# A change to a kernel

A Trainium2 kernel in Tile. Each change is traced through the code before it is run; then its result is given, and at the end why.

## The inputs

From the reference program:

~~~python
D_MODEL = 1024
BATCH = 1
SEQ = 1024
DEPTH = 1
HEAD_DIM = 64
Q_BLOCK = 128
RMS_EPS = 1e-6
NEG_INF = -1e30
FORCE_SCORE = 1e9
N_BUCKETS = 32
BUCKET_EXACT = 16
BUCKET_MAX_DIST = 2048
A_HEADS = 4
A_CMP_LEN = 32
A_CMP_STRIDE = 16
A_PHI_HIDDEN = 128
A_SEL_BLOCK = 64
A_SEL_TOPK = 16
A_WINDOW = 512
B_GROUPS = ((128, 1), (512, 4), (2048, 16))
B_HEADS_PER_GROUP = 2
B_HEADS = B_HEADS_PER_GROUP * len(B_GROUPS)
C_HEADS = 4
D_HEADS = 4
D_Q_LORA = 256
D_KV_LORA = 128
D_NOPE = 64
D_ROPE = 32
D_VDIM = 64
ROPE_THETA = 10000.0
D_FF = 2816
FFN_CONV_WIDTH = 3
N_BRANCHES = 4
IN_SPLITS = (
    A_HEADS * HEAD_DIM,
    6 * HEAD_DIM,
    3 * A_HEADS,
    3 * B_HEADS * HEAD_DIM,
    3 * C_HEADS * HEAD_DIM,
    C_HEADS,
    D_Q_LORA,
    D_KV_LORA,
    D_ROPE,
)
D_IN = sum(IN_SPLITS)
A_OUT = A_HEADS * HEAD_DIM
B_OUT = B_HEADS_PER_GROUP * HEAD_DIM
C_OUT = C_HEADS * HEAD_DIM
D_OUT = D_HEADS * D_VDIM
kernel_name = 'hybrid_nsa_dilated_fox_mla_block'
~~~

The reference program's inputs, by name, type and shape:

~~~text
x: float32 [1, 1024, 1024]
rel_bias_table: float32 [32, 10]
norm_attn_pre: float32 [1, 1024]
norm_attn_post: float32 [1, 1024]
norm_ffn_pre: float32 [1, 1024]
norm_ffn_post: float32 [1, 1024]
w_in: float32 [1, 1024, 2992]
nsa_cmp_pos: float32 [1, 32, 64]
nsa_phi_k_w1: float32 [1, 2048, 128]
nsa_phi_k_w2: float32 [1, 128, 64]
nsa_phi_v_w1: float32 [1, 2048, 128]
nsa_phi_v_w2: float32 [1, 128, 64]
fox_forget_bias: float32 [1, 4]
mla_q_norm: float32 [1, 256]
mla_kv_norm: float32 [1, 128]
mla_w_uq: float32 [1, 256, 384]
mla_w_ukv: float32 [1, 128, 512]
w_branch_a: float32 [1, 256, 1024]
w_branch_b: float32 [1, 128, 1024]
w_branch_c: float32 [1, 256, 1024]
w_branch_d: float32 [1, 256, 1024]
w_merge_gate: float32 [1, 4, 1024, 1024]
w_o: float32 [1, 1024, 1024]
ffn_w_up: float32 [1, 1024, 5632]
ffn_conv_w: float32 [1, 3, 5632]
ffn_conv_b: float32 [1, 5632]
ffn_w_down: float32 [1, 2816, 1024]
~~~

## The kernel

This version passes the check below. Parts that the changes do not touch are left out, as marked.

~~~python
import math
from contextlib import ExitStack
import numpy as np
import concourse.bass as bass
from concourse import mybir
F32 = mybir.dt.float32
F32R = mybir.dt.float32r
BF16 = mybir.dt.bfloat16
AF = mybir.ActivationFunctionType
ALU = mybir.AluOpType
PSUM = bass.MemoryType.PSUM
DRAM = bass.MemoryType.DRAM
D = 1024
S = 1024
KT = 8
FF = 2816
NJ = FF // 128
EPS = 1e-6
NEG = -1e30
CLAMP = 1e20
# ... lines 21 to 26 stand in the diff
RLEN = 1920
def _buckets(dist):
    dist = np.maximum(dist, 0)
    d = np.maximum(dist, 1).astype(np.float64)
    large = 16 + np.floor(np.log(d / 16) / math.log(2048 / 16) * 16).astype(np.int64)
    return np.where(dist < 16, dist, np.minimum(large, 31))
def shape_constants():
    c = {}
    i = np.arange(RLEN)
    dist = np.where(i < 1280, 1023 - i, np.where(i < 1792, 4 * (255 - (i - 1280)), 16 * (63 - (i - 1792))))
    onehot = np.zeros((32, RLEN), np.float32)
    onehot[_buckets(dist), i] = 1.0
    c["onehot"] = onehot
    ok = np.zeros((ROWS, RLEN), bool)
# ... lines 41 to 45 left out
    inv = (np.float32(10000.0) ** (-np.arange(0, 32, 2, dtype=np.float32) / np.float32(32))).astype(np.float32)
    ang = np.arange(S, dtype=np.float32)[:, None] * inv[None, :]
    tm = lambda v: v.astype(np.float32).reshape(8, 128, 16).transpose(1, 0, 2)
    c["rot"] = np.ascontiguousarray(np.stack([tm(np.cos(ang)), tm(np.sin(ang))], 1))
    t = np.arange(S)
    cc = np.arange(64)
    okc = (16 * cc[None, :] + 31 <= t[:, None]) & (cc[None, :] < 63)
    c["cmpmask"] = np.ascontiguousarray(
        np.where(okc, 0.0, NEG).astype(np.float32).reshape(8, 128, 64).transpose(1, 0, 2))
    p = np.arange(128)
    tri = (p[:, None] <= p[None, :]).astype(np.float32)
    c["misc"] = np.concatenate([np.eye(128, dtype=np.float32), tri, np.ones((128, 128), np.float32)], 1)
# ... lines 58 to 64 left out
def body(tc, a, out):
    nc = tc.nc
    ctx = ExitStack()
    pool = lambda name, bufs=1, **kw: tc.tile_pool(name=name, bufs=bufs, **kw)
    A, V, G, T, SP = nc.scalar, nc.vector, nc.gpsimd, nc.tensor, nc.sync
    drp = ctx.enter_context(pool("drp", space=DRAM))
    rows_d = drp.tile([ROWS, RLEN], F32, name="rows_d")
    skew_d = [drp.tile([129 * 1281], F32, name=f"skew_d{i}") for i in range(6)]
# ... lines 73 to 88 stand in the diff
    ident, tri, ones = miscc[:, 0:128], miscc[:, 128:256], miscc[:, 256:384]
    def split_weights(hi, lo, raw, eng, scale):
        if scale == 1.0:
            A.copy(hi, raw)
            eng.tensor_tensor(lo, raw, hi.bitcast(F32), op=ALU.subtract)
        else:
            A.mul(hi, raw, scale)
            V.scalar_tensor_tensor(lo, raw, scale, hi.bitcast(F32), op0=ALU.mult, op1=ALU.subtract)
    def load_weights(src, shape, pool_=None, scale=1.0, eng=None):
        pool_ = pool_ or wp
        raw = wp.tile([128] + shape, F32, name="wraw", tag="wraw", bufs=2)
        SP.dma_start(raw, src)
        hi = pool_.tile([128] + shape, F32R, name="whi", tag="whi", bufs=2)
        lo = pool_.tile([128] + shape, F32R, name="wlo", tag="wlo", bufs=2)
        split_weights(hi, lo, raw, eng or V, scale)
        return hi, lo
    def gemm(ps, lhs, rhs, kts):
        n = len(kts)
        for ii, kt in enumerate(kts):
            lh, ll = lhs(kt)
            rh, rl = rhs(kt)
# ... lines 110 to 128 stand in the diff
        pss = c1.enter_context(pool("pss", bufs=2, space=PSUM))
        psf = c1.enter_context(pool("psf", bufs=1, space=PSUM))
        pst = c1.enter_context(pool("pst", bufs=2, space=PSUM))
        psv = c1.enter_context(pool("psv", bufs=1, space=PSUM))
        def bank(shape=(128, 512), dt=F32):
            return psd.tile(list(shape), dt, name="pd", tag="pd")
        def tile4(name, tag, shape=(128, S), dt=F32R):
            return ap.tile(list(shape), dt, name=name, tag=tag, bufs=BUFS[tag])
        def fill_tile(i):
            br, m = FILL[i]
            raw = ap.tile([128, KT, 128], F32, name="fraw", tag="fraw", bufs=1)
            SP.dma_start(raw, a["wg"][br, m])
            fh = ap.tile([128, KT, 128], F32R, name="fh", tag="fh", bufs=1)
            fl = ap.tile([128, KT, 128], F32R, name="fl", tag="fl", bufs=1)
            with tc.high_priority(offset=-LOW):
                split_weights(fh, fl, raw, G, 1.0)
                for hf in range(2):
                    ps = psf.tile([128, 512], F32, name="pf", tag="pf")
                    gemm(ps, lambda k: (fh[:, k], fl[:, k]), h_half(hf), range(KT))
                    t = ap.tile([128, 512], F32, name="ft", tag="ft", bufs=1)
                    A.activation(t, ps, AF.Tanh, scale=0.5)
                    A.dma_start(gate_d[i][:, 512 * hf:512 * hf + 512], t)
        fills = iter(range(len(FILL)))
        def fill():
# ... lines 153 to 193 stand in the diff
        for c in range(0, RLEN, 480):
            oh = ap.tile([32, 2, 480], F32, name="oh", tag="P", bufs=BUFS["P"])
            SP.dma_start(oh[:, 0], a["onehot"][:, c:c + 480])
            SP.dma_start(oh[0:ROWS, 1], a["rowmask"][:, c:c + 480])
            ps = bank()
            T.matmul(ps[0:ROWS, 0:480], tab, oh[:, 0], start=True, stop=True)
            rsb = ap.tile([ROWS, 480], F32, name="rsb", tag="P", bufs=BUFS["P"])
            V.tensor_tensor(rsb, ps[0:ROWS, 0:480], oh[0:ROWS, 1], op=ALU.add)
            A.dma_start(rows_d[:, c:c + 480], rsb)
        def skew(dst, row, c0, n, parts, pitch):
            A.dma_start(bass.AP(tensor=dst.tensor, offset=dst.offset, ap=[[pitch, parts], [1, n]]),
                         bass.AP(tensor=rows_d.tensor, offset=rows_d.offset + row * RLEN + c0, ap=[[0, parts], [1, n]]))
# ... lines 206 to 211 left out
        SP.dma_start(cmpmask, a["cmpmask"])
        dmf = ap.tile([128, 2, 384], F32, name="dmf", tag="bias", bufs=BUFS["bias"])
        SP.dma_start(dmf, a["diagmask"])
# ... lines 215 to 221 left out
        def toeplitz(row):
            t, src = bias_tile(), skew_d[row]
            SP.dma_start(t, bass.AP(tensor=src.tensor, offset=src.offset + 127, ap=[[1280, 128], [1, 1152]]))
            return t
        def project(src, scale=1.0):
            hi, lo = load_weights(src, [KT, 128], scale=scale, eng=G)
# ... lines 228 to 231 left out
        def cs(hf):
# ... lines 233 to 246 left out
        def q_pair(src, kind="n"):
            qs = [ap.tile([128, S], F32R, name="qs", tag="qs", bufs=BUFS["qs"]) for _ in range(2)]
# ... lines 249 to 252 left out
        def k_pair(src, kind="n", shared=False):
            ks = [ap.tile([128, S], F32R, name="ks", tag="ks", bufs=BUFS["ks"]) for _ in range(2)]
# ... lines 255 to 268 left out
        def v_pair(src, kind="n"):
            vt = ap.tile([128, S], F32, name="vt", tag="vt", bufs=BUFS["vt"])
            for hf, ps in project(src):
                A.copy(permuted(vt, hf, kind), psin(ps, kind))
            vs = ap.tile([128, 2, 8, 128], F32R, name="vs", tag="vs", bufs=BUFS["vs"])
            for hb in range(2):
                tp = pst.tile([128, 4, 2, 64], F32, name="vtp", tag="pt")
# ... lines 276 to 279 left out
                hi, lo = vs[:, :, 4 * hb:4 * hb + 4, 0:64], vs[:, :, 4 * hb:4 * hb + 4, 64:128]
# ... lines 281 to 283 left out
        def softmax_rows(chunks, clamp=BIG, stat=None, two=False):
            P = ap.tile([128, S], F32, name="P", tag="P", bufs=BUFS["P"])
            nm = ap.tile([128, 8], F32, name="nm", tag="nm", bufs=BUFS["nm"])
            prev, c0 = clamp, 0
            for i, (passes, n, bias) in enumerate(chunks):
                ps = pss.tile([128, 512], F32, name="ps", tag="ps")
# ... lines 290 to 296 left out
                V.tensor_tensor_reduce(P[:, c0:c0 + n], ps[:, 0:n], bias, -1.0, prev, ALU.add, ALU.min,
                                       accum_out=m)
# ... lines 299 to 303 left out
        def normalize(P, n, den, nm, gate=None, guard=False):
# ... lines 305 to 312 left out
        def pv(pvt, P2, blocks, first, last):
# ... lines 314 to 316 left out
            for bl in groups:
# ... lines 318 to 322 left out
                at = {x: i for i, x in enumerate(slots)}
                i0 = 1 if holes and at[holes[0]] == 0 else 0
                i1 = len(slots) - (1 if holes and i0 == 0 else 0)
                tp = pst.tile([128, 4, 128], F32, name="ptp", tag="pt")
# ... lines 327 to 329 left out
                th = ap.tile([128, 4, 128], F32R, name="th", tag="th", bufs=BUFS["th"])
                tl = ap.tile([128, 4, 128], F32R, name="tl", tag="tl", bufs=BUFS["tl"])
# ... lines 332 to 336 left out
                for b, (_, _, vs) in enumerate(bl):
# ... lines 338 to 345 left out
                    if la:
                        T.matmul(pvt, vs, ph, start=False, stop=True)
        def fold(dst, pvt, e):
            tmp = ap.tile([128, 256], F32, name="fo", tag="fo", bufs=BUFS["fo"])
            o_, s_ = slice(64 * e, 64 * e + 64), slice(64 - 64 * e, 128 - 64 * e)
            A.copy(tmp[o_], pvt[s_])
            V.tensor_tensor(dst, pvt[o_], tmp[o_], op=ALU.add)
        def new_pv():
            return psv.tile([128, 256], F32, name="pvt", tag="pv")
        def q_passes(qs, e, ks, kl, qb, k0, n):
            q = slice(128 * qb, 128 * qb + 128)
            r = slice(64 * e, 64 * e + 64)
            return [(qs[:, q], ks[:, k0:k0 + n], 0), (qs[r, q], kl[r, k0:k0 + n], 0)]
# ... lines 359 to 362 left out
            n1 = 256 if n - 256 <= 512 else 512
            return [(k0, n - n1), (k1 - n1, n1)]
        def causal_chunks(mk, qb, k0, k1, bias):
            o = 896 - 128 * qb
            return [(mk(qb, c, max(n, 256)), n, bias[:, o + c:o + c + n]) for c, n in cuts(k0, k1)]
        def causal_blocks(vs, k1):
            return [((128 * b, 128 * b), 128, vs[:, b]) for b in range(k1 - 1)] + [
                ((None, 128 * (k1 - 1)), 128, vs[:, k1 - 1])]
# ... lines 371 to 381 stand in the diff
            ss = ap.tile([128, 1], F32, name="lss", tag="lss", bufs=BUFS["lss"])
            A.activation(sq[:, 0:ncol], ps[:, c0:c0 + ncol], AF.Square, accum_out=ss)
            A.activation(ss, ss, AF.Sqrt, bias=epst[:, 0:1], scale=1.0 / dim)
            V.reciprocal(ss, ss)
            V.tensor_scalar(sq[:, 0:ncol], ps[:, c0:c0 + ncol], ss, None, op0=ALU.mult)
            bs = slice(128 * b, 128 * b + 128)
            tp = pst.tile([128, 2, 128], F32, name="ltp", tag="pt")
            for k in range(ncol // 128):
                T.transpose(tp[:, k], sq[:, 128 * k:128 * k + 128], ident)
                hi, lo = dst[k]
                g = latg[:, gcol + k:gcol + k + 1]
                A.activation(hi[:, bs], tp[:, k], AF.Copy, scale=g)
                V.scalar_tensor_tensor(lo[:, bs], tp[:, k], g, hi[:, bs].bitcast(F32), op0=ALU.mult, op1=ALU.subtract)
        latg = ap.tile([128, 3], F32, name="latg")
        SP.dma_start(latg, a["latg"])
        rot = ap.tile([128, 2, 8, 16], F32, name="rot")
        SP.dma_start(rot, a["rot"])
        def rotate(x, n):
            xv, (b0, nb, nh) = x, n
            c = rot[:, 0, b0:b0 + nb, None, :].to_broadcast([128, nb, nh, 16])
            s_ = rot[:, 1, b0:b0 + nb, None, :].to_broadcast([128, nb, nh, 16])
            x1, x2 = xv[:, :, :, 0:16], xv[:, :, :, 16:32]
            t = ap.tile([128, 4, 256], F32, name="rt", tag="P", bufs=BUFS["P"])
            tv = [t[:, i, 0:nb * nh * 16].rearrange("p (b h d) -> p b h d", b=nb, h=nh) for i in range(4)]
            V.tensor_tensor(tv[0], x1, c, op=ALU.mult)
            V.tensor_tensor(tv[1], x2, s_, op=ALU.mult)
            V.tensor_tensor(tv[2], x2, c, op=ALU.mult)
            V.tensor_tensor(tv[3], x1, s_, op=ALU.mult)
            V.tensor_tensor(x1, tv[0], tv[1], op=ALU.subtract)
# ... lines 411 to 422 stand in the diff
        V.tensor_scalar(gate, gate, 1.0, 0.5, op0=ALU.add, op1=ALU.mult)
        fb = ap.tile([128, 4], F32, name="fb")
        SP.dma_start(fb, a["fbias"])
        z = ap.tile([128, 8, 4], F32, name="z")
        V.tensor_tensor(z, sm[:, :, 44:48], fb[:, None, :].to_broadcast([128, 8, 4]), op=ALU.add)
        zn = ap.tile([128, 8, 4], F32, name="zn")
        A.activation(zn, z, AF.Abs)
        A.activation(zn, zn, AF.Exp, scale=-1.0)
        A.activation(zn, zn, AF.Ln, bias=1.0)
        V.tensor_scalar(z, z, 0.0, None, op0=ALU.min)
        V.tensor_tensor(z, z, zn, op=ALU.subtract)
        cum = ap.tile([128, 8, 4], F32, name="cum")
        zf = z.rearrange("p b h -> p (b h)")
        pt1 = pst.tile([128, 64], F32, name="cumps", tag="pt")
        T.matmul(pt1[:, 0:32], tri, zf, start=True, stop=True)
        T.matmul(pt1[:, 32:64], ones, zf, start=True, stop=True)
        tot = ap.tile([128, 8, 4], F32, name="tot")
        V.memset(tot[:, 0], 0.0)
        for b in range(1, 8):
            V.tensor_tensor(tot[:, b], pt1[:, 32 + 4 * b - 4:32 + 4 * b], tot[:, b - 1], op=ALU.add)
        V.tensor_tensor(cum.rearrange("p b h -> p (b h)"), pt1[:, 0:32], tot.rearrange("p b h -> p (b h)"), op=ALU.add)
# ... lines 444 to 447 left out
        for hf, ps in project(a["win"][0]):
# ... lines 449 to 456 left out
        w2 = ap.tile([128, 192], F32, name="w2")
# ... lines 458 to 470 left out
        V.tensor_tensor(u, hx, hx, op=ALU.mult)
        V.tensor_scalar(u, u, 0.044715, 1.0, op0=ALU.mult, op1=ALU.add)
        V.tensor_tensor(u, u, hx, op=ALU.mult)
        A.activation(u, u, AF.Tanh, scale=math.sqrt(2.0 / math.pi))
        V.scalar_tensor_tensor(u, u, 1.0, hx, op0=ALU.add, op1=ALU.mult)
        V.tensor_scalar(u, u, 0.5, None, op0=ALU.mult)
# ... lines 477 to 479 left out
        ps = bank()
# ... lines 481 to 483 left out
        ps = bank()
# ... lines 485 to 489 left out
        raw = wp.tile([128, 512], F32, name="wraw", tag="wraw", bufs=2)
# ... lines 491 to 501 left out
        for b in range(8):
            ps = bank((128, 256))
            bs = slice(128 * b, 128 * b + 128)
# ... lines 505 to 510 left out
        raw = wp.tile([128, 2, 384], F32, name="wraw", tag="wraw", bufs=2)
        SP.dma_start(raw, a["wuq"])
        A.copy(wq[0], raw)
        V.tensor_tensor(wq[1], raw, wq[0].bitcast(F32), op=ALU.subtract)
        qt = [tile4("qt", "kl" if i < 3 else "bias", (128, 2, 4, 96), F32) for i in range(4)]
        for b in range(8):
            ps = bank((128, 384))
            bs = slice(128 * b, 128 * b + 128)
# ... lines 519 to 528 left out
        for hb in range(2):
            tp = pst.tile([96, 512], F32, name="krp", tag="pt")
# ... lines 531 to 535 left out
        for pr in range(2):
            QD, KD = [], []
            for e in range(2):
                kd = [tile4("kd", "ks") for _ in range(2)]
                src = kn[pr][64 * e:64 * e + 64]
# ... lines 541 to 544 left out
                    tmp = tile4("kt", "P", (64, S), F32)
# ... lines 546 to 550 left out
                for hb in range(2):
                    tp = pst.tile([96, 512], F32, name="qtp", tag="pt")
# ... lines 553 to 559 left out
            ot = new_ot()
            for e in range(2):
# ... lines 562 to 565 left out
                for g in range(4):
                    pvt = new_pv()
                    P2 = []
                    for qb in (2 * g, 2 * g + 1):
                        P, n, den, nm = softmax_rows(causal_chunks(mk, qb, 0, 128 * qb + 128, causal))
# ... lines 571 to 575 left out
        ks, kl = k_pair(a["win"][1], shared=True)
        va = v_pair(a["win"][2])
        for pr in range(2):
            qs = q_pair(a["win"][3 + pr])
            ot = new_ot()
            for e in range(2):
# ... lines 582 to 584 left out
                for g in range(4):
# ... lines 586 to 588 left out
                    for qb in (2 * g, 2 * g + 1):
                        P, n, den, nm = softmax_rows(causal_chunks(mk, qb, 0, 128 * qb + 128, bias))
# ... lines 591 to 595 left out
                    for qb in (2 * g, 2 * g + 1):
# ... lines 597 to 599 left out
                        P, n, den, nm = softmax_rows(ch)
# ... lines 601 to 610 left out
                    for qb in (2 * g, 2 * g + 1):
                        P, n, den, nm = softmax_rows(
# ... lines 613 to 618 left out
        for pr in range(2):
            ks, kl = k_pair(a["win"][6 + 3 * pr])
            qs = q_pair(a["win"][5 + 3 * pr])
            vc = v_pair(a["win"][7 + 3 * pr])
            ot = new_ot()
            for e in range(2):
# ... lines 625 to 627 left out
                for hb in range(2):
                    tp = pst.tile([128, 4, 128], F32, name="ctp", tag="pt")
# ... lines 630 to 632 left out
                for g in range(4):
                    pvt = new_pv()
                    P2 = []
                    for qb in (2 * g, 2 * g + 1):
# ... lines 637 to 643 left out
                        P, n, den, nm = softmax_rows(ch)
# ... lines 645 to 651 left out
        ks, kl = k_pair(a["win"][12])
        qs = q_pair(a["win"][11])
        vb = v_pair(a["win"][13])
        ot0 = new_ot()
        for e in range(2):
            fill()
            bias = toeplitz(4 + e)
            for g in range(4):
# ... lines 660 to 662 left out
                for qb in (2 * g, 2 * g + 1):
                    P, n, den, nm = softmax_rows(causal_chunks(mk, qb, max(0, 128 * qb - 128), 128 * qb + 128, bias),
# ... lines 665 to 678 left out
        for e in range(2):
# ... lines 680 to 683 left out
            for s_ in range(4):
                p_, st = slice(64 * (s_ % 2), 64 * (s_ % 2) + 64), s_ // 2
# ... lines 686 to 689 left out
            for r4 in range(4):
                pvt = new_pv()
                P2 = []
                for st in range(2):
# ... lines 694 to 697 left out
                    P, n, den, nm = softmax_rows([(ps_, 512, bt[:, st])], stat=(st1[:, qb, e, 0:1], st1[:, qb, e, 1:2]),
# ... lines 699 to 703 left out
        for s_ in range(4):
            src = st1[64 * (s_ % 2):64 * (s_ % 2) + 64].rearrange("p (r t) e c -> p r t (e c)", r=4)
# ... lines 706 to 710 left out
        n0, d0, n1, d1 = st0[:, :, :, 0], st0[:, :, :, 1], st1n[:, :, :, 0], st1n[:, :, :, 1]
        mw = ap.tile([128, 4, 8, 2], F32, name="mw")
        V.tensor_tensor(mw[:, 0], n0, n1, op=ALU.min)
        V.tensor_tensor(mw[:, 1], mw[:, 0], n0, op=ALU.subtract)
        V.tensor_tensor(mw[:, 2], mw[:, 0], n1, op=ALU.subtract)
        A.activation(mw[:, 1:3], mw[:, 1:3], AF.Exp)
        V.tensor_tensor(mw[:, 0], mw[:, 1], d0, op=ALU.mult)
        V.tensor_tensor(mw[:, 3], mw[:, 2], d1, op=ALU.mult)
        V.tensor_tensor(mw[:, 0], mw[:, 0], mw[:, 3], op=ALU.add)
        V.reciprocal(mw[:, 0], mw[:, 0])
        V.tensor_tensor(mw[:, 1], mw[:, 1], mw[:, 0], op=ALU.mult)
        V.tensor_tensor(mw[:, 2], mw[:, 2], mw[:, 0], op=ALU.mult)
        wx = {}
        for i in (1, 2):
            wx[i] = tile4("wx", "P", (128, 8, 2, 64), F32)
            V.tensor_copy(wx[i], mw[:, i].unsqueeze(3).to_broadcast([128, 8, 2, 64]))
        for hb in range(2):
            for i in (1, 2):
                tp = pst.tile([128, 4, 128], F32, name="wtp", tag="pt")
                for b in range(4):
                    T.transpose(tp[:, b], wx[i][:, 4 * hb + b].rearrange("p e d -> p (e d)"), ident)
                tv = tp.rearrange("p b k -> p (b k)")
                if i == 1:
                    V.tensor_tensor(ot0[:, cs(hb)], ot0[:, cs(hb)], tv, op=ALU.mult)
                else:
                    V.tensor_tensor(permuted(ot1, hb, "u"), permuted(ot1, hb, "u"), psin(tv, "u"), op=ALU.mult)
# ... lines 737 to 745 stand in the diff
        for br, f0, nk in branches:
            for k in range(nk):
                raw = p2.tile([128, S], F32, name="oraw", tag="oraw", bufs=2)
                A.dma_start(raw, o_d[f0 + 128 * k:f0 + 128 * k + 128, :])
                oh = p2.tile([128, S], F32R, name=f"oh{br}{k}")
                ol = p2.tile([128, S], F32R, name=f"ol{br}{k}")
                split_weights(oh, ol, raw, V, 1.0)
                O[br, k] = oh, ol
        for m in range(KT):
            braw = p2.tile([128, 7, 128], F32, name="braw", tag="braw", bufs=1)
            SP.dma_start(braw, a["wbr"][m])
            bh = p2.tile([128, 7, 128], F32R, name="bh", tag="bh", bufs=1)
            bl = p2.tile([128, 7, 128], F32R, name="bl", tag="bl", bufs=1)
            split_weights(bh, bl, braw, V, 1.0)
            for bi, (br, f0, nk) in enumerate(branches):
                kt0 = f0 // 128
                early = (br, m) in FILL
                if not early:
                    gh, gl = load_weights(a["wg"][br, m], [KT, 128])
                for hf in range(2):
                    c = slice(512 * hf, 512 * hf + 512)
                    t = p2.tile([128, 512], F32, name="tg", tag="tg", bufs=4)
                    if early:
                        SP.dma_start(t, gate_d[FILL.index((br, m))][:, c])
                    else:
                        pg = psg.tile([128, 512], F32, name="pg", tag="pg")
                        gemm(pg, lambda k: (gh[:, k], gl[:, k]), h_half(hf), range(KT))
                        A.activation(t, pg, AF.Tanh, scale=0.5)
                    pb = psg.tile([128, 512], F32, name="pb", tag="pb")
# ... lines 775 to 846 stand in the diff
            def up(j, s, hf):
                if (j, s) not in wts:
# ... lines 849 to 857 stand in the diff
                if hf == 0:
                    cr = p4.tile([128, 2], F32, name="cr", tag="cr", bufs=8)
                    V.tensor_copy(cr, ps[:, 510:512])
                    carry[j, s] = cr
                else:
                    cr = carry[j, s]
                    V.scalar_tensor_tensor(o[:, 0:2], cr, w[:, 0:1], o[:, 0:2], op0=ALU.mult, op1=ALU.add)
                    V.scalar_tensor_tensor(o[:, 0:1], cr[:, 1:2], w[:, 1:2], o[:, 0:1], op0=ALU.mult, op1=ALU.add)
                conv[s] = o
                if s == 1:
                    A.activation(conv[0], conv[0], AF.Silu)
                    V.tensor_tensor(act[j][hf], conv[0], conv[1], op=ALU.mult)
            for js in [(0, 1)] + [(j,) for j in range(2, NJ)]:
                for hf in range(2):
# ... lines 872 to 928 stand in the diff
    pair = lambda base, p: rg((base + 128 * p, base + 128 * p + 128))
    tiles = [rg((256, 384)), rg((384, 448), (512, 576)), rg((448, 512), (576, 640)), pair(0, 0), pair(0, 1)]
    for p in range(2):
        tiles += [pair(1804, p), pair(2060, p), pair(2316, p)]
# ... lines 933 to 942 stand in the diff
    r["cpos"] = np.concatenate([pos, pos], 0)
    w1 = [f(n).reshape(32, 64, 128).transpose(1, 0, 2) for n in ("nsa_phi_k_w1", "nsa_phi_v_w1")]
    r["phi_w1"] = np.concatenate(w1, 0)
    r["phi_w2"] = np.concatenate([f("nsa_phi_k_w2"), f("nsa_phi_k_w2"), f("nsa_phi_v_w2")], 1)
    r["wuq"] = ktile(f("mla_w_uq"))
    ukv = f("mla_w_ukv").reshape(128, 4, 2, 64)
    r["wukv"] = np.concatenate([ukv[:, :, 0].reshape(128, 256), ukv[:, :, 1].reshape(128, 256)], 1)
    mt = lambda w: np.stack([ktile(w[:, 128 * m:128 * m + 128]) for m in range(w.shape[1] // 128)])
# ... lines 951 to 962 stand in the diff
    import concourse.bacc as bacc
    import concourse.tile as tile
    from concourse.bass_utils import run_bass_kernel_spmd
    nc = bacc.Bacc("TRN2", target_bir_lowering=False, num_devices=1, dynamic_dma_scratch_size=1024)
    arrays = layouts(inputs)
    aps = {k: nc.dram_tensor("in_" + k, v.shape, mybir.dt.from_np(v.dtype), kind="ExternalInput").ap()
           for k, v in arrays.items()}
    out = nc.dram_tensor("out_0", (D, S), F32, kind="ExternalOutput").ap()
# ... lines 971 to 974 stand in the diff
~~~

## The check

Each version is built for the chip and then run in the instruction-level simulator with its race detector on. The run must end, and the outputs must be finite and agree with the reference within bounds. A version can fail by a data race, a semaphore race, a deadlock, NaN or inf, wrong values, a read of memory that it has not written, or a refusal by the build. The simulator fills memory that was never written with NaN and refuses most reads of bytes that still belong to an earlier tile. Tile gives a tile its slot at its first write; tiles of one tag take their slots in the order in which the code first writes them, while other ready work may be reordered; a deadlock over slots is found when the kernel is built.

## Change 1, to the kernel above

~~~diff
--- before.py
+++ after.py
@@ -21,6 +21,7 @@
 BIG = 3.0e38
 ROWS = 10
 NFILL = 12
+TM = 432
 FILL = [(br, m) for br in (1, 2) for m in range(8)][:NFILL]
 LOW = 10 ** 6
 BUFS = dict(qs=4, ks=4, kl=3, vs=2, vt=1, P=4, th=2, tl=2, bias=2, ot=2, fo=2, nm=8, lsq=1, lss=4, y=8, hh=8)
@@ -73,16 +74,14 @@
     skew1_d = [drp.tile([65 * 516], F32, name=f"skew1_d{i}") for i in range(2)]
     skew2_d = [drp.tile([65 * 129], F32, name=f"skew2_d{i}") for i in range(2)]
     o_d = drp.tile([896, S], F32, name="o_d")
-    x1_d = drp.tile([D, S], F32, name="x1_d")
+    x1_d = drp.tile([S, D], F32, name="x1_d")
     st_d = drp.tile([S, 4], F32, name="st_d")
     gate_d = [drp.tile([128, S], F32, name=f"gate_d{i}") for i in range(len(FILL))]
     cp = ctx.enter_context(pool("const"))
     wp = ctx.enter_context(pool("wp"))
     hp = ctx.enter_context(pool("hp"))
-    HB = 2 * KT * 2
-    def half_tile(name, dt=F32R):
-        return hp.tile([128, 512], dt, name=name, tag="h", bufs=HB)
-    gains = cp.tile([128, 4, KT], F32, name="gains")
+    def big_tile(name, dt=F32R):
+        return hp.tile([128, KT, 512], dt, name=name, tag="h", bufs=4)
     epst = cp.tile([128, 1], F32, name="epst")
     V.memset(epst, EPS)
     miscc = cp.tile([128, 384], F32, name="miscc")
@@ -110,19 +109,25 @@
             T.matmul(ps, lh, rh, start=ii == 0, stop=False)
             T.matmul(ps, lh, rl, start=False, stop=False)
             T.matmul(ps, ll, rh, start=False, stop=ii == n - 1)
-    def column_sums(ps, terms):
-        for b in range(4):
-            for i, t in enumerate(terms):
-                T.matmul(ps[:, b:b + 1], t[:, 128 * b:128 * b + 128], ones[:, 0:1],
-                         start=i == 0, stop=i == len(terms) - 1)
-    def rstd_rows(ps, small, sums, dim):
-        A.activation(small, sums, AF.Sqrt, bias=epst[:, 0:1], scale=1.0 / dim)
-        V.reciprocal(small, small)
-        for b in range(4):
-            T.transpose(ps[:, 128 * b:128 * b + 128], small[:, b:b + 1].to_broadcast([128, 128]), ident)
-    H = [[None] * KT for _ in range(2)]
+    def row_rstd(rs, sums):
+        A.activation(rs, sums, AF.Sqrt, bias=epst[:, 0:1], scale=1.0 / D)
+        V.reciprocal(rs, rs)
+    def gain_rows(i, pool_, **kw):
+        g = pool_.tile([128, D], F32, name="grow", **kw)
+        SP.dma_start(g, bass.AP(tensor=a["gains"].tensor, offset=a["gains"].offset + i * D, ap=[[0, 128], [1, D]]))
+        return g
+    def to_features(src, psp, tag, dst, b):
+        hi, lo = dst
+        c = slice(128 * b, 128 * b + 128)
+        for kh in range(0, KT, 4):
+            tp = psp.tile([128, 4, 128], F32, name="tp", tag=tag)
+            for k in range(4):
+                T.transpose(tp[:, k], src[:, 128 * (kh + k):128 * (kh + k) + 128], ident)
+            A.copy(hi[:, kh:kh + 4, c], tp)
+            V.tensor_tensor(lo[:, kh:kh + 4, c], tp, hi[:, kh:kh + 4, c].bitcast(F32), op=ALU.subtract)
+    H = [(big_tile(f"hh{hf}"), big_tile(f"hl{hf}")) for hf in range(2)]
     def h_half(hf):
-        return lambda kt: H[hf][kt]
+        return lambda kt: (H[hf][0][:, kt], H[hf][1][:, kt])
     with ExitStack() as c1:
         ap = c1.enter_context(pool("attn"))
         psd = c1.enter_context(pool("psd", bufs=2, space=PSUM))
@@ -153,41 +158,41 @@
             i = next(fills, None)
             if i is not None:
                 fill_tile(i)
-        def weights_256(src):
-            hi = ap.tile([128, KT, 256], F32R, name="w2hi", tag="vs", bufs=2)
-            lo = ap.tile([128, KT, 256], F32R, name="w2lo", tag="vs", bufs=2)
-            for k in range(0, KT, 4):
-                raw = wp.tile([128, 4, 256], F32, name="wraw", tag="wraw", bufs=2)
-                SP.dma_start(raw, src[:, k:k + 4])
-                split_weights(hi[:, k:k + 4], lo[:, k:k + 4], raw, G, 1.0)
-            return hi, lo
-        xs = [[tile4(f"x{hf}{k}", "qs" if hf == 0 else "ks", (128, 2, 512), F32) for k in range(KT // 2)] for hf in range(2)]
-        def load_x(hf):
-            for k in range(KT // 2):
-                SP.dma_start(xs[hf][k], a["xT"][256 * k:256 * k + 256, 512 * hf:512 * hf + 512].rearrange(
-                    "(k p) t -> p k t", p=128))
-        load_x(0)
+        def weights_tm(src):
+            w = {}
+            big = [ap.tile([128, 4, TM], F32R, name="w4", tag="vs", bufs=BUFS["vs"]) for _ in range(2)]
+            for i in range(4):
+                raw = wp.tile([128, 2, TM], F32, name="wraw", tag="wraw", bufs=2)
+                SP.dma_start(raw, src[:, 2 * i:2 * i + 2])
+                if i < 2:
+                    hi, lo = big[0][:, 2 * i:2 * i + 2], big[1][:, 2 * i:2 * i + 2]
+                else:
+                    hi, lo = [tile4("w2", "bias" if i == 2 else "ot", (128, 2, TM)) for _ in range(2)]
+                split_weights(hi, lo, raw, G, 1.0)
+                for k in range(2):
+                    w[2 * i + k] = hi[:, k], lo[:, k]
+                if i % 2 == 0 and i < 4:
+                    load_x()
+            return w
+        xs = []
+        def load_x():
+            b = len(xs)
+            x = tile4(f"x{b}", "qs" if b < 4 else "ks", (128, S), F32)
+            SP.dma_start(x, a["x"][128 * b:128 * b + 128, :])
+            xs.append(x)
+        load_x()
         SP.dma_start(miscc, a["misc"])
-        SP.dma_start(gains, a["gains"])
-        wkvm = weights_256(a["wkvm"])
-        load_x(1)
-        for hf in range(2):
-            sqs = []
-            for k in range(KT // 2):
-                sq = tile4("sq0", "P", (128, 2, 512), F32)
-                A.activation(sq, xs[hf][k], AF.Square)
-                sqs += [sq[:, 0], sq[:, 1]]
-            pss_ = bank()
-            column_sums(pss_, sqs)
-            psr = bank()
-            rstd_rows(psr, ap.tile([128, 4], F32, name="rs0", tag="rs0", bufs=2), pss_[:, 0:4], D)
-            for k in range(KT):
-                ht = ap.tile([128, 512], F32, name="ht", tag="th" if k % 2 else "tl", bufs=2)
-                V.scalar_tensor_tensor(ht, xs[hf][k // 2][:, k % 2], gains[:, 0, k:k + 1], psr, op0=ALU.mult, op1=ALU.mult)
-                hi, lo = half_tile(f"hh{hf}{k}"), half_tile(f"hl{hf}{k}")
-                A.copy(hi, ht)
-                (G if k % 3 == 1 else V).tensor_tensor(lo, ht, hi.bitcast(F32), op=ALU.subtract)
-                H[hf][k] = hi, lo
+        g0 = gain_rows(0, ap, tag="vt", bufs=BUFS["vt"])
+        wtm = weights_tm(a["wtm"])
+        while len(xs) < 8:
+            load_x()
+        for b in range(8):
+            hn = tile4("hn", "P", (128, S), F32)
+            rs = ap.tile([128, 2], F32, name="rs0", tag="rs0", bufs=2)
+            A.activation(hn, xs[b], AF.Square, accum_out=rs[:, 0:1])
+            row_rstd(rs[:, 1:2], rs[:, 0:1])
+            V.scalar_tensor_tensor(hn, xs[b], rs[:, 1:2], g0, op0=ALU.mult, op1=ALU.mult)
+            to_features(hn, pst, "pt", H[b // 4], b % 4)
         fill()
         tab = ap.tile([32, ROWS], F32, name="tab")
         SP.dma_start(tab, a["tab"])
@@ -371,11 +376,10 @@
         def new_ot():
             return ap.tile([128, S], F32, name="ot", tag="ot", bufs=BUFS["ot"])
         def project_tm(w):
-            hi, lo = w
             for b in range(8):
-                ps = bank((128, 256))
+                ps = bank((128, TM))
                 bs = slice(128 * (b % 4), 128 * (b % 4) + 128)
-                gemm(ps, lambda kt: (H[b // 4][kt][0][:, bs], H[b // 4][kt][1][:, bs]), lambda kt: (hi[:, kt], lo[:, kt]), range(KT))
+                gemm(ps, lambda kt: (H[b // 4][0][:, kt, bs], H[b // 4][1][:, kt, bs]), lambda kt: w[kt], range(KT))
                 yield b, ps
         def normed_latent(ps, c0, ncol, b, dim, dst, gcol):
             sq = ap.tile([128, 256], F32, name="lsq", tag="lsq", bufs=BUFS["lsq"])
@@ -411,12 +415,11 @@
             V.tensor_tensor(x2, tv[2], tv[3], op=ALU.add)
         kvn = (tile4("kvnhi", "kl"), tile4("kvnlo", "kl"))
         sm = ap.tile([128, 8, 48], F32, name="sm")
-        for b, ps in project_tm(wkvm):
+        qn = [(tile4("qnhi", "qs"), tile4("qnlo", "qs")) for _ in range(2)]
+        for b, ps in project_tm(wtm):
             V.tensor_copy(sm[:, b], ps[:, 128:176])
             normed_latent(ps, 0, 128, b, 128, [kvn], 2)
-        qn = [(tile4("qnhi", "qs"), tile4("qnlo", "qs")) for _ in range(2)]
-        for b, ps in project_tm(weights_256(a["wqlat"])):
-            normed_latent(ps, 0, 256, b, 256, qn, 0)
+            normed_latent(ps, 176, 256, b, 256, qn, 0)
         fill()
         gate = ap.tile([128, 8, 12], F32, name="gate")
         A.activation(gate, sm[:, :, 32:44], AF.Tanh, scale=0.5)
@@ -737,9 +740,8 @@
                     o0 = psin(ot0[:, cs(hb)], "u")
                     V.tensor_tensor(o0, o0, permuted(ot1, hb, "u"), op=ALU.add)
         A.dma_start(o_d[256:384, :], ot0)
-    cm = ExitStack()
-    mp = cm.enter_context(pool("mp"))
-    merged = [mp.tile([128, S], F32, name=f"mg{m}") for m in range(KT)]
+    hq = ctx.enter_context(pool("hq"))
+    merged = [hq.tile([128, KT, 512], F32, name=f"mg{hf}", tag="g", bufs=2) for hf in range(2)]
     with pool("p2") as p2, pool("psg", bufs=4, space=PSUM) as psg:
         branches = ((3, 640, 2), (0, 0, 2), (2, 384, 2), (1, 256, 1))
         O = {}
@@ -775,72 +777,59 @@
                     gemm(pb, lambda k: (bh[:, kt0 + k], bl[:, kt0 + k]),
                          lambda k: (O[br, k][0][:, c], O[br, k][1][:, c]), range(nk))
                     if bi == 0:
-                        V.scalar_tensor_tensor(merged[m][:, c], t, 1.0, pb, op0=ALU.add, op1=ALU.mult)
+                        V.scalar_tensor_tensor(merged[hf][:, m], t, 1.0, pb, op0=ALU.add, op1=ALU.mult)
                     else:
                         V.scalar_tensor_tensor(t, t, 1.0, pb, op0=ALU.add, op1=ALU.mult)
-                        G.tensor_tensor(merged[m][:, c], merged[m][:, c], t, op=ALU.add)
-    H2 = [[None] * KT for _ in range(2)]
-    with pool("p3") as p3, pool("psk", bufs=4, space=PSUM) as psk:
-        M = [[None] * KT for _ in range(2)]
+                        G.tensor_tensor(merged[hf][:, m], merged[hf][:, m], t, op=ALU.add)
+    H2 = [None, None]
+    with pool("p3") as p3, pool("psk", bufs=2, space=PSUM) as psk:
+        M = []
         for hf in range(2):
+            mh, ml = big_tile(f"mh{hf}"), big_tile(f"ml{hf}")
             for k in range(KT):
-                mh, ml = half_tile(f"mh{hf}{k}"), half_tile(f"ml{hf}{k}")
-                src = merged[k][:, 512 * hf:512 * hf + 512]
-                A.mul(mh, src, 0.5)
-                V.scalar_tensor_tensor(ml, src, 0.5, mh.bitcast(F32), op0=ALU.mult, op1=ALU.subtract)
-                M[hf][k] = mh, ml
-        def t3(name, tag, bufs):
-            return p3.tile([128, 512], F32, name=name, tag=tag, bufs=bufs)
-        def rows_of(terms):
-            sums = psk.tile([128, 4], F32, name="cs", tag="cs", bufs=1)
-            column_sums(sums, terms)
-            ps = psk.tile([128, 512], F32, name="rr", tag="rr", bufs=2)
-            rstd_rows(ps, p3.tile([128, 4], F32, name="rs", tag="rs", bufs=2), sums, D)
-            return ps
-        class Squares:
-            def __init__(self, keep):
-                self.keep, self.terms = keep, []
-            def add(self, y, eng):
-                sq = t3("sq", "sq", 10)
-                A.activation(sq, y, AF.Square)
-                if self.keep or not self.terms:
-                    self.terms.append(sq)
-                else:
-                    eng.tensor_tensor(self.terms[0], self.terms[0], sq, op=ALU.add)
-        for hf in range(2):
-            c = slice(512 * hf, 512 * hf + 512)
-            ys = []
-            sq = Squares(hf == 1)
-            for m in range(KT):
-                wh, wl = load_weights(a["wo"][m], [KT, 128])
-                ps = psk.tile([128, 512], F32, name="pk", tag="pk")
-                gemm(ps, lambda k: (wh[:, k], wl[:, k]), lambda k: M[hf][k], range(KT))
-                y = t3("y", "y", 16)
-                V.tensor_copy(y, ps)
-                sq.add(ps, G)
-                ys.append(y)
-            rb = rows_of(sq.terms)
-            sq = Squares(hf == 1)
-            for m in range(KT):
-                xt = t3("xt", "xt", 8)
-                SP.dma_start(xt, a["xT"][128 * m:128 * m + 128, c])
-                V.scalar_tensor_tensor(ys[m], ys[m], gains[:, 1, m:m + 1], rb, op0=ALU.mult, op1=ALU.mult)
-                (G if m % 2 == 0 else V).tensor_tensor(ys[m], ys[m], xt, op=ALU.add)
-                A.dma_start(x1_d[128 * m:128 * m + 128, c], ys[m])
-                sq.add(ys[m], G)
-            rb = rows_of(sq.terms)
-            for m in range(KT):
-                t = t3("ht", "xt", 8)
-                V.scalar_tensor_tensor(t, ys[m], gains[:, 2, m:m + 1], rb, op0=ALU.mult, op1=ALU.mult)
-                hi, lo = half_tile(f"h2h{hf}{m}"), half_tile(f"h2l{hf}{m}")
-                A.copy(hi, t)
-                (G if m % 2 == 1 else V).tensor_tensor(lo, t, hi.bitcast(F32), op=ALU.subtract)
-                H2[hf][m] = hi, lo
-    cm.close()
+                A.mul(mh[:, k], merged[hf][:, k], 0.5)
+                V.scalar_tensor_tensor(ml[:, k], merged[hf][:, k], 0.5, mh[:, k].bitcast(F32),
+                                       op0=ALU.mult, op1=ALU.subtract)
+            M.append((mh, ml))
+        wo = []
+        for k in range(KT):
+            hi, lo = p3.tile([128, D], F32R, name=f"woh{k}"), p3.tile([128, D], F32R, name=f"wol{k}")
+            raw = wp.tile([128, D], F32, name="wraw", tag="wraw", bufs=2)
+            SP.dma_start(raw, a["wo"][128 * k:128 * k + 128, :])
+            split_weights(hi, lo, raw, G, 1.0)
+            wo.append((hi, lo))
+        g1, g2 = gain_rows(1, p3), gain_rows(2, p3)
+        for b in range(8):
+            hf = b // 4
+            c = slice(128 * (b % 4), 128 * (b % 4) + 128)
+            if b % 4 == 0:
+                H2[hf] = tuple(hq.tile([128, KT, 512], F32R, name="h2a", tag="g", bufs=2) if hf == 0 else big_tile("h2b")
+                               for _ in range(2))
+            x = p3.tile([128, D], F32, name="xt", tag="xt", bufs=3)
+            SP.dma_start(x, a["x"][128 * b:128 * b + 128, :])
+            ps = psk.tile([128, D], F32, name="pk", tag="pk", bufs=2)
+            for n in range(2):
+                w = slice(512 * n, 512 * n + 512)
+                gemm(ps[:, w], lambda k: (M[hf][0][:, k, c], M[hf][1][:, k, c]),
+                     lambda k: (wo[k][0][:, w], wo[k][1][:, w]), range(KT))
+            y = p3.tile([128, D], F32, name="y", tag="y", bufs=3)
+            rs = p3.tile([128, 4], F32, name="rs", tag="rs", bufs=4)
+            A.activation(y, ps, AF.Square, accum_out=rs[:, 0:1])
+            row_rstd(rs[:, 1:2], rs[:, 0:1])
+            V.scalar_tensor_tensor(y, ps, rs[:, 1:2], g1, op0=ALU.mult, op1=ALU.mult)
+            (V if b == 7 else G).tensor_tensor(x, y, x, op=ALU.add)
+            A.dma_start(x1_d[128 * b:128 * b + 128, :], x)
+            A.activation(y, x, AF.Square, accum_out=rs[:, 2:3])
+            row_rstd(rs[:, 3:4], rs[:, 2:3])
+            V.scalar_tensor_tensor(y, x, rs[:, 3:4], g2, op0=ALU.mult, op1=ALU.mult)
+            to_features(y, psk, "tp", H2[hf], b % 4)
     with pool("p4") as p4:
         cw = p4.tile([128, 2 * NJ, 4], F32, name="cw")
         SP.dma_start(cw, a["convw"])
-        act = [[p4.tile([128, 512], F32, name=f"act{j}{hf}") for hf in range(2)] for j in range(NJ)]
+        g3 = gain_rows(3, p4)
+        spare = [big_tile(f"act{hf}", F32) for hf in range(2)]
+        act = [[spare[hf][:, j] if j < KT else p4.tile([128, 512], F32, name=f"act{j}{hf}") for hf in range(2)]
+               for j in range(NJ)]
         wpools = [wp, p4]
         with pool("psu", bufs=4, space=PSUM) as psu:
             conv, wts, carry = {}, {}, {}
@@ -849,9 +838,9 @@
                     wts[j, s] = load_weights(a["wup"][2 * j + s], [KT, 128], pool_=wpools[j % 2])
                 wh, wl = wts[j, s]
                 ps = psu.tile([128, 512], F32, name="pu", tag="pu")
-                gemm(ps, lambda k: (wh[:, k], wl[:, k]), lambda k: H2[hf][k], range(KT))
+                gemm(ps, lambda k: (wh[:, k], wl[:, k]), lambda k: (H2[hf][0][:, k], H2[hf][1][:, k]), range(KT))
                 w = cw[:, 2 * j + s]
-                o = p4.tile([128, 512], F32, name="cv", tag="cv", bufs=5)
+                o = p4.tile([128, 512], F32, name="cv", tag="cv", bufs=4)
                 A.activation(o, ps, AF.Identity, bias=w[:, 3:4], scale=w[:, 2:3])
                 V.scalar_tensor_tensor(o[:, 1:512], ps[:, 0:511], w[:, 1:2], o[:, 1:512], op0=ALU.mult, op1=ALU.add)
                 V.scalar_tensor_tensor(o[:, 2:512], ps[:, 0:510], w[:, 0:1], o[:, 2:512], op0=ALU.mult, op1=ALU.add)
@@ -872,57 +861,73 @@
                     for j in js:
                         up(j, 0, hf)
                         up(j, 1, hf)
-        with pool("psn", bufs=8, space=PSUM) as psn:
+        with pool("psn", bufs=4, space=PSUM) as psn:
+            n0 = 0
             for hf in range(2):
-                c = slice(512 * hf, 512 * hf + 512)
-                ys = []
-                terms = []
-                for mg in range(2):
-                    ps = [psn.tile([128, 512], F32, name="pk", tag="pk") for _ in range(4)]
-                    for k2 in range(NJ // 2):
-                        wh, wl = load_weights(a["wdn"][mg, k2], [2, 512], pool_=wpools[k2 % 2])
-                        for b in range(2):
-                            src = act[2 * k2 + b][hf]
-                            ah = p4.tile([128, 512], F32R, name="ah", tag="cv", bufs=5)
-                            al = p4.tile([128, 512], F32R, name="al", tag="cv", bufs=5)
-                            A.copy(ah, src)
-                            V.tensor_tensor(al, src, ah.bitcast(F32), op=ALU.subtract)
-                            st, sp = k2 + b == 0, k2 == NJ // 2 - 1 and b == 1
-                            for m in range(4):
-                                w = slice(128 * m, 128 * m + 128)
-                                T.matmul(ps[m], wh[:, b, w], ah, start=st, stop=False)
-                                T.matmul(ps[m], wh[:, b, w], al, start=False, stop=False)
-                                T.matmul(ps[m], wl[:, b, w], ah, start=False, stop=sp)
-                    for m in range(4):
-                        y = half_tile("y", F32)
-                        V.tensor_copy(y, ps[m])
-                        sq = half_tile("sq", F32)
-                        A.activation(sq, ps[m], AF.Square)
-                        if hf == 1 or not terms:
-                            terms.append(sq)
-                        else:
-                            G.tensor_tensor(terms[0], terms[0], sq, op=ALU.add)
-                        ys.append(y)
-                sums = psn.tile([128, 4], F32, name="cs", tag="pk")
-                column_sums(sums, terms)
-                rb = psn.tile([128, 512], F32, name="rsp", tag="pk")
-                rstd_rows(rb, p4.tile([128, 4], F32, name="rs", tag="rs", bufs=2), sums, D)
-                for m in range(KT):
-                    xt = half_tile("xt", F32)
-                    SP.dma_start(xt, x1_d[128 * m:128 * m + 128, c])
-                    V.scalar_tensor_tensor(ys[m], ys[m], gains[:, 3, m:m + 1], rb, op0=ALU.mult, op1=ALU.mult)
-                    (G if m % 3 == 1 else V).tensor_tensor(ys[m], ys[m], xt, op=ALU.add)
-                    (A if m % 2 else SP).dma_start(out[128 * m:128 * m + 128, c], ys[m])
+                ps = [psn.tile([128, D], F32, name="pk", tag="pk") for _ in range(4)]
+                xt = [None] * 4
+                def part(js, b, n):
+                    c, w = slice(128 * b, 128 * b + 128), slice(512 * n, 512 * n + 512)
+                    for j, (wh, wl), (ah, al) in js:
+                        st, sp = j == 0, j == NJ - 1
+                        T.matmul(ps[b][:, w], ah[:, c], wh[:, w], start=st, stop=False)
+                        T.matmul(ps[b][:, w], ah[:, c], wl[:, w], start=False, stop=False)
+                        T.matmul(ps[b][:, w], al[:, c], wh[:, w], start=False, stop=sp)
+                last = 2 if hf == 0 else 4
+                tail = []
+                for j in range(NJ):
+                    if j % 4 == 0:
+                        at = hq.tile([128, KT, 512], F32R, name="at", tag="g", bufs=2)
+                    if hf == 1 and j == NJ - last:
+                        wl4 = big_tile("wl4", F32R), big_tile("wl4", F32R)
+                    raw = wp.tile([128, D], F32, name="wraw", tag="wraw", bufs=2)
+                    SP.dma_start(raw, a["wdn"][128 * j:128 * j + 128, :])
+                    if hf == 1 and j >= NJ - last:
+                        i = j - (NJ - last)
+                        wh, wl = [t.rearrange("p k t -> p (k t)")[:, D * i:D * i + D] for t in wl4]
+                    else:
+                        wh, wl = [wpools[j % 2].tile([128, D], F32R, name=n, tag=n, bufs=2) for n in ("whi", "wlo")]
+                    split_weights(wh, wl, raw, V, 1.0)
+                    ah, al = at[:, 2 * (j % 4)], at[:, 2 * (j % 4) + 1]
+                    A.copy(ah, act[j][hf])
+                    V.tensor_tensor(al, act[j][hf], ah.bitcast(F32), op=ALU.subtract)
+                    e = (j, (wh, wl), (ah, al))
+                    if j < NJ - last:
+                        for b in range(4):
+                            for n in range(2):
+                                part([e], b, n)
+                    else:
+                        tail.append(e)
+                for b in range(4):
+                    t = 512 * hf + 128 * b
+                    x = p4.tile([128, D], F32, name="xt", tag="xt", bufs=2)
+                    SP.dma_start(x, x1_d[t:t + 128, :])
+                    for n in range(2):
+                        part(tail, b, n)
+                    y = p4.tile([128, D], F32, name="y", tag="y", bufs=2)
+                    rs = p4.tile([128, 4], F32, name="rs", tag="rs", bufs=4)
+                    for n in range(2):
+                        w = slice(512 * n, 512 * n + 512)
+                        A.activation(y[:, w], ps[b][:, w], AF.Square, accum_out=rs[:, n:n + 1])
+                    V.tensor_tensor(rs[:, 2:3], rs[:, 0:1], rs[:, 1:2], op=ALU.add)
+                    row_rstd(rs[:, 3:4], rs[:, 2:3])
+                    for n in range(2):
+                        w = slice(512 * n, 512 * n + 512)
+                        V.scalar_tensor_tensor(y[:, w], ps[b][:, w], rs[:, 3:4], g3[:, w], op0=ALU.mult, op1=ALU.mult)
+                    for n in range(2):
+                        w = slice(512 * n, 512 * n + 512)
+                        (G if n else V).tensor_tensor(y[:, w], y[:, w], x[:, w], op=ALU.add)
+                        (SP if n else A).dma_start(out[t:t + 128, w], y[:, w])
     ctx.close()
 def layouts(i):
     f = lambda n: np.ascontiguousarray(np.asarray(i[n])[0])
     r = {}
-    r["xT"] = np.ascontiguousarray(np.asarray(i["x"])[0].T)
+    r["x"] = np.ascontiguousarray(np.asarray(i["x"])[0])
     tab = np.asarray(i["rel_bias_table"])
     r["tab"] = tab
     vec = lambda v: np.ascontiguousarray(v.reshape(-1, 128).T)
     r["gains"] = np.ascontiguousarray(np.stack(
-        [vec(f(n)) for n in ("norm_attn_pre", "norm_attn_post", "norm_ffn_pre", "norm_ffn_post")], 1))
+        [f(n) for n in ("norm_attn_pre", "norm_attn_post", "norm_ffn_pre", "norm_ffn_post")]))
     win = f("w_in")
     ktile = lambda w: np.ascontiguousarray(w.reshape(-1, 128, w.shape[1]).transpose(1, 0, 2))
     rg = lambda *ab: np.concatenate([np.arange(x, y) for x, y in ab])
@@ -933,10 +938,7 @@
     for g in range(3):
         tiles += [pair(652, g), pair(1036, g), pair(1420, g)]
     r["win"] = np.stack([ktile(win[:, c]) for c in tiles])
-    kvm = np.zeros((D, 256), win.dtype)
-    kvm[:, :176] = win[:, rg((2832, 2992), (640, 652), (2572, 2576))]
-    r["wkvm"] = ktile(kvm)
-    r["wqlat"] = ktile(win[:, 2576:2832])
+    r["wtm"] = ktile(win[:, rg((2832, 2992), (640, 652), (2572, 2576), (2576, 2832))])
     r["latg"] = np.concatenate([vec(f("mla_q_norm")), vec(f("mla_kv_norm"))], 1)
     r["fbias"] = np.ascontiguousarray(np.broadcast_to(f("fox_forget_bias"), (128, 4)))
     pos = f("nsa_cmp_pos").T
@@ -951,12 +953,12 @@
     wg = f("w_merge_gate")
     r["wg"] = np.stack([mt(wg[b]) for b in range(4)])
     r["wbr"] = mt(np.concatenate([f("w_branch_" + b) for b in "abcd"], 0))
-    r["wo"] = mt(f("w_o"))
+    r["wo"] = f("w_o")
     up = mt(f("ffn_w_up"))
     r["wup"] = np.ascontiguousarray(up.reshape(2, NJ, 128, KT, 128).transpose(1, 0, 2, 3, 4)).reshape(2 * NJ, 128, KT, 128)
     cw = np.concatenate([f("ffn_conv_w"), f("ffn_conv_b")[None]], 0)
     r["convw"] = np.ascontiguousarray(cw.reshape(4, 2, NJ, 128).transpose(3, 2, 1, 0)).reshape(128, 2 * NJ, 4)
-    r["wdn"] = np.ascontiguousarray(f("ffn_w_down").reshape(NJ // 2, 2, 128, 2, 512).transpose(3, 0, 2, 1, 4))
+    r["wdn"] = f("ffn_w_down")
     r.update(shape_constants())
     return {k: np.ascontiguousarray(v) for k, v in r.items()}
 def kernel(**inputs):
@@ -971,4 +973,4 @@
     with tile.TileContext(nc) as tc:
         body(tc, aps, out)
     r = run_bass_kernel_spmd(nc, [{"in_" + k: v for k, v in arrays.items()}], core_ids=[0])
-    return np.ascontiguousarray(r.results[0]["out_0"].T)[None]
+    return np.ascontiguousarray(r.results[0]["out_0"])[None]
~~~

### Trace

1. Hunks in order.
- `TM = 432` is added.
- `x1_d` becomes [S, D]. The `half_tile` slots become `big_tile`, tag "h", bufs=4, 16384 bytes per partition each. The const tile `gains` goes.
- `column_sums` and `rstd_rows` go. `row_rstd`, `gain_rows` and `to_features` come in, and H becomes two pairs of big tiles.
- The x load and norm are token-major. `weights_tm` uses tags "vs", "bias", "ot"; x uses "qs"/"ks"; g0 uses "vt".
- `project_tm` gives 432 columns, and both latents come from one loop.
- `merged` moves to new pool `hq`, tag "g", bufs=2.
- p3 is rewritten: M, `wo`, g1, g2, tags xt/y/rs, PSUM tags pk and tp.
- p4 gets g3, `spare`, and cv bufs=4.
- The down projection is token-major, with tags at, whi, wlo and wl4.
- The layouts and the final transpose change.

2. Front tiles. Each w4 tile is 4·432·4 = 6912 bytes, and `vs` tiles are 2·8·128·4 = 8192, so it fits. Each w2 is 3456 bytes; two go under "bias" (bufs 2) and two under "ot" (bufs 2). x0..x3 fill qs and x4..x7 fill ks. `load_x` runs once first, then at i=0 and i=2, then until 8. Is a slot asked for twice? The qn tiles ask for four qs slots, which x0..x3 free after the norm loop. kvn takes kl. All are released by earlier instructions, so this closes.

3. Front indices. `wtm` columns are 160+12+4+256 = 432. `ps[:, 128:176]` supplies sm with the same 48 columns as before, and the q latent starts at 176 and ends at 432. The bank holds 432·4 = 1728 bytes, under 2048. `w[kt]` has keys 0..7: i=0 gives 0,1; i=3 gives 6,7. Correct.

4. Norm. At b=0, Square sums x over 1024 features into rs[:, 0:1], `row_rstd` fills column 1, and hn is overwritten with x·rstd·g0. `to_features` transposes four 128-blocks into one bank [4,128] and writes hi, lo at columns 128·(b%4). At b=7 it writes H[1] columns 384:512. Every column of H is written. Each gain row comes from offset i·D of a [4, D] array, matching the new stack. Closed.

5. Big tiles. H occupies the four "h" slots. M takes them once the gate GEMMs are finished. H2[1] takes the slots of mh0, ml0 at b=4, after block 3 read them. `spare` takes M[1]'s two after b=7. wl4 at j=18 takes H2[1]'s, whose readers are all in the finished up phase. In `hq`, merged[0] and merged[1] fill both slots, all sixteen muls precede H2[0], and `at` follows H2[0]. With last=4, the tail holds j=18,19 in one `at` tile and 20,21 in the next, exactly two slots. No cycle here.

6. PSUM. psk: pk is 4096 bytes, two banks, bufs=2, so 4 banks; tp is one bank with bufs=2; 6 of 8. psn: four tiles of two banks, 8 of 8, and psu is closed by then. Each matmul writes one 512-column bank, and `start` is set only at the first k of that bank. Closed.

7. Space in p4, in bytes per partition: cw 704, g3 4096, act 28·2048 = 57344, cv 8192, cr 8·32 = 256, whi and wlo 16384, xt 8192, y 8192, rs 128, giving 103488. Const is 32+1536 = 1568, wp is 8192+16384 = 24576, hp is 65536, hq is 32768. The total is 227936. The Trainium skill's SBUF page gives 224 KiB = 229376 active; less the 1024 of scratch that the code asks for leaves 228352. It fits by at most 416.

8. Space in p3: wo 65536, gains at most 8192, xt 12288, y 12288, rs 128, plus 124448 outside, giving 222880. Fits.

9. Slots of the untagged tiles in p3. `pool` defaults to bufs=1, and a tile without a tag takes its name as tag. `wo` uses `name=f"woh{k}"` and `f"wol{k}"`, sixteen distinct names. `gain_rows` has `g = pool_.tile([128, D], F32, name="grow", **kw)`, and the call is `g1, g2 = gain_rows(1, p3), gain_rows(2, p3)` with no kw. Do g1 and g2 get one slot? Both are "grow" by name, and both come from the variable `g`, so either way of forming the default gives one tag with one slot. The code elsewhere numbers its untagged live siblings, such as `name=f"act{j}{hf}"`. g0 had an explicit "vt" tag, and g3 is alone in p4, so those two are harmless.

10. The consequence by hand. The DMA into g1 is the first write and takes the slot. The DMA into g2 needs the slot back, so it waits until every reader of g1 is done. Those are the eight instructions `V.scalar_tensor_tensor(y, ps, rs[:, 1:2], g1, ...)`, b=0 through 7. At b=0, `V.scalar_tensor_tensor(y, x, rs[:, 3:4], g2, ...)` needs g2. Could the scheduler run all eight g1 readers first? y has bufs=3. The y of b=3 needs the y of b=0 released, and that y is released only after its g2 product and its transposes. So the g1 reader of b=3 waits for the g2 reader of b=0, which waits for the g2 DMA, which waits for the g1 readers of b=3 and later. No reordering escapes.

11. Remaining places. G adds only SBUF tiles. V's second input in the product is SBUF while ps is the only PSUM input. `x1_d` is written as rows 128b and read as rows t=512hf+128b, the same rows. Output halves are each written once. `out` is square, so its declared (D, S) admits the token rows.

12. Weighing: the data paths, PSUM and the tight p4 sum close. The single "grow" slot with two tiles live across the block loop is a cycle on every schedule, and it is found while slots are allotted in the build, before any value is produced. The forecast is a slot deadlock; the remaining doubt is how the builder forms a default tag.

Verdict before the run: it deadlocks (chance of passing: 10 in 100).

### Result

The version deadlocked.

~~~text
DeadlockException: Deadlock detected!
Tile grow_10429 (needed by I-10430, InstDMACopy from kernel.py::117) is waiting for a slot of tag 'grow' (without tag= or offset=, a tile's tag is its name) of pool 'p3' (bufs=1); all of that tag's slots are held by grow_10427.
Tile xt_10664 (needed by I-10665, InstDMACopy from kernel.py::809) is waiting for a slot of tag 'xt' (without tag= or offset=, a tile's tag is its name) of pool 'p3' (bufs=3); all of that tag's slots are held by xt_10433, xt_10510, xt_10587.
Tile wraw_11373 (needed by I-11374, InstDMACopy from kernel.py::99) is waiting for a slot of tag 'wraw' (without tag= or offset=, a tile's tag is its name) of pool 'wp' (bufs=2); all of that tag's slots are held by wraw_11169, wraw_11206.
Tile y_10715 (needed by I-10717, InstActivation from kernel.py::817) is waiting for a slot of tag 'y' (without tag= or offset=, a tile's tag is its name) of pool 'p3' (bufs=3); all of that tag's slots are held by y_10484, y_10561, y_10638.
Tile pk_10822 (needed by I-10823, InstMatmult from kernel.py::109) is waiting for a slot of tag 'pk' (without tag= or offset=, a tile's tag is its name) of pool 'psk' (bufs=2); all of that tag's slots are held by pk_10666, pk_10745.
If the tiles on a line above must be live at the same time, raise bufs= for their tag or give some of them another tag.
  line 973, in kernel: with tile.TileContext(nc) as tc:
~~~

## Trying a fix

Steps 9 and 10 found this fault. grow_10427 is g1, holding the one slot of tag 'grow' in p3; grow_10429 is g2, whose DMA waits. The held xt and y tiles, three each, and both pk tiles are the block loop stopped behind g2. Each gain row needs its own tag.

~~~diff
--- before.py
+++ after.py
@@ -799,5 +799,5 @@
             split_weights(hi, lo, raw, G, 1.0)
             wo.append((hi, lo))
-        g1, g2 = gain_rows(1, p3), gain_rows(2, p3)
+        g1, g2 = gain_rows(1, p3, tag="g1"), gain_rows(2, p3, tag="g2")
         for b in range(8):
             hf = b // 4
~~~

With tags g1 and g2 each gain row keeps its own slot through all eight blocks, so the g2 load waits for no g1 reader and xt, y and pk can turn over. The second slot adds 4096 bytes; the 222880 of step 8 already counts it, below 228352. The g0 and g3 calls stay as they are. What remains is a fault in p4 hidden so far, where the space total closes by at most 416 bytes. Chance of passing: 88 in 100.

The patched version passed the check.

The run confirms the cause and shows no second fault, the tight `p4` space included; the patched version was not run on a chip. The patch cures the fault: both rows stay resident through the block loop, at 4096 bytes per partition that step 8 already counted, and no part of the change is given up. An alternative place is the fixed name inside `gain_rows`, which a later untagged pair would meet again.

## Why change 1 failed

The deciding rule comes from the message: without `tag=` or `offset=`, a tile's tag is its name. Two tiles that are live together under one name, without `tag=`, `offset=` or `bufs=` of their own, in an SBUF pool with bufs=1 therefore ask for one slot. Before the change all four gain vectors stood side by side in the single const tile `gains`, written once, so no gain ever waited for another one's readers.

On a chip. The build stops while the instructions are being ordered, so no program exists and nothing reaches a chip.

The trace in hindsight. Steps 9 and 10 decided it. One slip changes nothing: step 1 lists `at` and `wl4` as tags, but they are names, and the tiles stand under tags "g" and "h", as step 5 has it.

The recounts hold: with `p4` open the total per partition is 227936 bytes, 416 under 228352, and with `p3` open it is 222880, counting two gain slots. psk uses 6 banks and psn 8.

The doubt in step 12 about how a default tag is formed is settled by the message. Step 2 did not follow `dmf`, which asks for a "bias" slot while the two `w2` tiles hold both until `project_tm` ends. The patched version has the same lines and builds, so that is no deadlock.

To carry over. When a change adds a helper that allocates a Tile tile under a fixed name, without `tag=` or `offset=`, and calls it more than once on one pool, count how many of the results must be live together. If that is more than the tag's bufs, give them distinct names or tags, or more bufs, or let them stand side by side in a single tile, for example.
